# A change to a kernel

A Trainium2 kernel in raw Bass. Each change is traced through the code before it is run; then its result is given, and at the end why.

## The inputs

From the reference program:

~~~python
D_MODEL = 1024
BATCH = 1
SEQ = 256
DEPTH = 2
BLOCK = 128
EPS = 1e-6
NEG = -1e30
MLA_HEADS = 8
MLA_Q_RANK = 256
MLA_KV_RANK = 128
MLA_NOPE = 64
MLA_ROPE = 32
MLA_V = 64
MLA_WIDTH = MLA_HEADS * MLA_V
ROPE_THETA = 10000.0
SWA_HEADS = 8
SWA_KV_HEADS = 2
SWA_GROUP = SWA_HEADS // SWA_KV_HEADS
SWA_HEAD_DIM = 64
SWA_WINDOW = 128
SWA_WIDTH = SWA_HEADS * SWA_HEAD_DIM
SWA_KV_WIDTH = SWA_KV_HEADS * SWA_HEAD_DIM
DIFF_HEADS = 4
DIFF_HEAD_DIM = 64
DIFF_WIDTH = DIFF_HEADS * 2 * DIFF_HEAD_DIM
REL_BUCKETS = 32
REL_MAX_DIST = 128
REL_HEADS = SWA_HEADS + DIFF_HEADS
N_BRANCH = 3
IN_SPLITS = (MLA_Q_RANK, MLA_KV_RANK, MLA_ROPE, MLA_WIDTH,
             SWA_WIDTH, SWA_KV_WIDTH, SWA_KV_WIDTH, SWA_WIDTH,
             DIFF_WIDTH, DIFF_WIDTH, DIFF_WIDTH, DIFF_WIDTH,
             N_BRANCH * D_MODEL)
IN_COLS = sum(IN_SPLITS)
N_EVEN = (DEPTH + 1) // 2
N_ODD = DEPTH // 2
LRU_WIDTH = D_MODEL // 2
LRU_BLOCKS = 8
LRU_BLOCK = LRU_WIDTH // LRU_BLOCKS
TOP_K = 2
def setup_inputs(seed=0):
    out = dict(first_inputs(seed))
    for name, value in second_inputs(seed + 1).items():
        if name != "x":
            out[name + "_2"] = value
    return out
def setup_inputs(seed=0):
    import zlib
    import numpy as np
    out = dict(_drawn_inputs(seed))
    spreads = {}
    factors = {'g_q': 4.65,
     'sink': 8.0,
     'norm_mix_2': 2.936,
     'norm_ffn_2': 2.77,
     'norm_final_2': 8.11,
     'ev_ga_b_2': 8.0,
     'ev_gx_b_2': 8.0,
     'ev_f_b_2': 15.131,
     'od_gate_b_2': 5.156,
     'od_head_norm_2': 4.667}
    for name, (base, spread) in spreads.items():
        noise = np.random.default_rng([zlib.crc32(name.encode()), seed]).standard_normal(out[name].shape)
        drawn = base * np.exp(spread * noise) if base else spread * noise
        out[name] = __import__('jax').numpy.asarray(drawn.astype(out[name].dtype))
    for name, factor in factors.items():
        out[name] = (out[name] * factor).astype(out[name].dtype)
    return out
~~~

## The kernel

This version passes the check below. Parts that the changes do not touch are left out, as marked.

~~~python
from contextlib import ExitStack
import numpy as np
import concourse.bass as bass
from concourse import mybir
F32 = mybir.dt.float32
F32R = mybir.dt.float32r
I32 = mybir.dt.int32
U32 = mybir.dt.uint32
ALU = mybir.AluOpType
ACT = mybir.ActivationFunctionType
AX_X = mybir.AxisListType.X
P = 128
EPS = 1e-6
NEG = -1e30
HEAD = 64
# ... lines 16 to 18 left out
def shape_constants(S):
# ... lines 20 to 44 left out
    before = (j < i)
# ... lines 46 to 50 left out
    return {name: np.ascontiguousarray(a.astype(np.float32)) for name, a in out.items()}
class Ticks:
    def __init__(self, known):
        self.known, self.counts = known, {}
    def tick(self, sem, *step, by=1):
        self.counts[sem.name] = self.counts.get(sem.name, 0) + by
        self.counts[(sem.name, *step)] = self.counts[sem.name]
        return by
    def when(self, sem, *step):
        return self.known.get((sem.name, *step), 1)
def two_blocks(nc, A, C, out, known):
    _, S, D = A["x"].shape
    L = A["w_in"].shape[0]
    KD, NT = D // P, S // P
    FF = A["ev_ffn_w1_2"].shape[2]
    NE, _, FE = A["od_exp_w1_2"].shape[1:]
    SLOT, RING = 2176, 6
    ticks = Ticks(known)
    tick, when = ticks.tick, ticks.when
    ctx = ExitStack()
    dense = ExitStack()
    def sb(name, *shape, dt=F32, within=ctx):
        t = within.enter_context(nc.sbuf_tensor(name, [P, int(np.prod(shape))], dt))[:, :]
        return split(t, *shape)
    def split(t, *shape):
        if len(shape) == 2:
            return t.rearrange("p (a b) -> p a b", b=shape[1])
        if len(shape) == 3:
            return t.rearrange("p (a b c) -> p a b c", b=shape[1], c=shape[2])
# ... lines 80 to 85 stand in the diff
    EHALF, ERING = KD * BLK // 2, 14
    POOL = EHALF * ERING
    PIECE, PIECES = KD * P, 4
    with ExitStack() as over:
        sb("below_hidden", 4096, within=over)
        hidden_hi, hidden_lo = (sb("hidden_" + n, 4, S, dt=F32R, within=over) for n in ("hi", "lo"))
        sb("below_pieces", 10240, within=over)
        piece_hi, piece_lo = (sb("piece_" + n, PIECES, PIECE, dt=F32R, within=over) for n in ("hi", "lo"))
        left_hi, left_lo = (sb("left_" + n, KD, S, dt=F32R, within=over) for n in ("hi", "lo"))
    pool = ctx.enter_context(nc.sbuf_tensor("pool", [P, POOL], F32))[:, :]
    taken = [0]
    def place(*shape):
        n = int(np.prod(shape))
        t = pool[:, taken[0]:taken[0] + n]
        taken[0] += n
        assert taken[0] <= POOL, taken[0]
        return split(t, *shape)
    expert_ring = pool
    ident = sb("ident", P)
    mean = {n: sb(f"mean{n}", P) for n in (1024, 256, 128)}
# ... lines 106 to 111 stand in the diff
    probs = split(sq_flat, 4, NT, S)
    sq = split(sq_flat, KD, S)
    sbias = sb("sbias", 2 * NT * S, within=dense)
    probsT = sb("probsT", 2, NT, S, within=dense)
    zeros_sb = split(sbias, 2 * NT * S)[:, 0:512]
    sbias = split(sbias, 2, NT, S)
    tmp = sb("tmp", 2, S, within=dense)
    dense.close()
    w_hi = [sb(f"w_hi{i}", EHALF, dt=F32R) for i in range(3)]
    w_lo = [sb(f"w_lo{i}", EHALF, dt=F32R) for i in range(3)]
    xe_hi, xe_lo = sb("xe_hi", KD, P, dt=F32R), sb("xe_lo", KD, P, dt=F32R)
    hT_hi, hT_lo = sb("hT_hi", 4, P, dt=F32R), sb("hT_lo", 4, P, dt=F32R)
# ... lines 124 to 134 stand in the diff
    table_up, lines = split(flat[:, 0:12 * 384], 12, 384), flat[:, 4608:5120]
    flip, onehot_sb, window_sb = flat[:, 5120:5248], flat[0:32, 5248:5760], None
    table = place(12, 384)
    z = {b: place(4, S) for b in "abc"}
    o = {"a": z["a"], "b": z["b"], "c": place(4, S)}
    cq_flat = place(3 * S)
    cq = split(cq_flat, 3, S)
    rowsA, rowsB = cq_flat[:, 0:P], cq_flat[:, P:2 * P]
    krope = place(S)
    qn, qr, kn = place(4, S), place(2, S), place(4, S)
    va = place(NT, 512)
# ... lines 146 to 148 left out
    xin = split(xin, NT, D)
# ... lines 150 to 178 left out
    ERING_FIRST = 8
    assert taken[0] <= (ERING_FIRST - 2) * EHALF
    taken[0] = (ERING_FIRST - 2) * EHALF
    gz, go = place(8, S), place(8, S)
    assert taken[0] <= ERING_FIRST * EHALF
# ... lines 184 to 186 left out
    bank = [ctx.enter_context(nc.psum_tensor(f"bank{i}", [P, 512], F32))[:, :] for i in range(8)]
# ... lines 188 to 191 left out
    for name in ("g_pre", "g_post", "b_ada", "norm_mix_2", "norm_ffn_2"):
        vector_rows(name, A[name].rearrange("l (c p) -> (l c) p", p=P), A[name].shape[0] * A[name].shape[1] // P, rowsA)
    vector_rows("norm_final_2", A["norm_final_2"].rearrange("(c p) -> c p", p=P), KD, rowsA)
    NA = rows[-1][3]
    for name in ("g_q", "g_kv", "g_sub", "ev_conv_b_2", "ev_ga_b_2", "ev_gx_b_2", "ev_lambda_2", "od_gate_b_2",
                 "od_head_norm_2", "c"):
        vector_rows(name, A[name].rearrange("l (c p) -> (l c) p", p=P), A[name].shape[0] * A[name].shape[1] // P, rowsB)
    vector_rows("ev_conv_w_2", A["ev_conv_w_2"].rearrange("l t (c p) -> (l t c) p", p=P), 16, rowsB)
# ... lines 200 to 204 left out
    def few(n):
        cursor[0] += n
        assert cursor[0] <= 512
        return small[:, cursor[0] - n:cursor[0]]
    c_act, c_t = few(8), few(8)
    modsum, mod, gain, gpost = few(24), few(24), few(8), few(8)
    sink = few(L * 8)
    rel_bias_sb = few(12)[0:32, :]
    iota8 = few(8)
    lamv, lamp, lame = split(few(4 * L), 4, L), few(2 * L), few(2 * L)
    nlam, gsub = few(L), few(L)
    mx, nmx, den, rden, esink, scl = (split(few(8), 4, 2) for _ in range(6))
    fb, eps = few(1), few(1)
    halfb, nsp = few(8), few(4)
    lru_s, lru_p = few(4), few(4)
    MAXI = NE + 3
    assert 2 * S < 4 * (P + 1)
# ... lines 222 to 227 stand in the diff
    loaded_gla, loaded_moe = sem("loaded_gla"), sem("loaded_moe")
    x_in = sem("x_in")
    lines_out, table_in = sem("lines_out"), sem("table_in")
    slot_loaded = [sem(f"slot_loaded{i}") for i in range(RING)]
    consts_set, rows_ready = sem("consts_set"), sem("rows_ready")
    psum_ready = sem("psum_ready")
    act_step, dve_step = sem("act_step"), sem("dve_step")
    x_ready, h_ready, sq_ready, rstd_ready = sem("x_ready"), sem("h_ready"), sem("sq_ready"), sem("rstd_ready")
    left_hi_ready, left_ready = sem("left_hi_ready"), sem("left_ready")
    piece_hi_ready, piece_ready = sem("piece_hi_ready"), sem("piece_ready")
# ... lines 238 to 252 left out
    tok_ready, loaded_norm = sem("tok_ready"), sem("loaded_norm")
    pos_ready = sem("pos_ready")
    item_products, item_scalar, item_vector = sem("item_products"), sem("item_scalar"), sem("item_vector")
    expert_loaded = [sem(f"expert_loaded{i}") for i in range(ERING)]
    last_scalar, last_products, last_vector = sem("last_scalar"), sem("last_products"), sem("last_vector")
# ... lines 258 to 261 left out
    def item(key, src, shape=None, copies=None):
# ... lines 263 to 266 left out
        at = (n % RING) * SLOT
        tile = split(ring[:, at:at + int(np.prod(shape))], *shape)
# ... lines 269 to 271 left out
    def cols(name, l, a, b, k=None):
        w = A[name][l]
# ... lines 274 to 277 left out
    for l in range(L):
# ... lines 279 to 286 left out
        for key, a, b in edges:
# ... lines 288 to 294 left out
            elif key == "ckv":
# ... lines 296 to 300 left out
            if key == "za1":
# ... lines 302 to 305 left out
                ukv = A["w_ukv"][l].rearrange("p (h d) -> p h d", d=2 * HEAD)
# ... lines 307 to 329 left out
    for i in range(NF + 1):
# ... lines 331 to 333 left out
        if i > 0:
            item(("f2", i - 1), A["ev_ffn_w2_2"][0][256 * i - 256:256 * i].rearrange("(k p) n -> p k n", p=P))
# ... lines 336 to 362 left out
    def psum(eng, *key):
        eng.wait_ge(psum_ready, when(psum_ready, *key))
        return bank[known.get(("bank", *key), 0)]
# ... lines 366 to 372 left out
    SCALE = {"a": float(HEAD + ROPE) ** -0.5, "b": HEAD ** -0.5, "c": HEAD ** -0.5, "f": HEAD ** -0.5}
    def value_cols(b, i):
        if b == "c":
            return 128, i // 2, 0
        return HEAD, i // 2, HEAD * (i % 2)
    CHUNKS = 4
    NBLK = FE // BLK
    halves = []
    for blk in range(NBLK + 1):
        if blk < NBLK:
            halves += [(1, blk, 0), (1, blk, 1), (3, blk, 0), (3, blk, 1)]
        if blk > 0:
            halves += [(2, blk - 1, 0), (2, blk - 1, 1)]
# ... lines 386 to 396 stand in the diff
            if n + 1 < NBLK and q == nth[1, n + 1, 1] + 2:
                steps += [("hT", n)]
        if q == NH - 1:
            steps += [("xe", 0), ("hT", NBLK - 1)]
        return steps
    def span(sem):
        return when(sem, "end") - when(sem, "begin") if known else 0
    def at(sem, i, *step, items=0):
        return i * span(sem) + (when(sem, *step) + items * span(sem))
    scratch = nc.dram_tensor("scratch", (12, 512), F32, kind="Internal").ap()
    block = ctx.enter_context(nc.Block())
    @block.tensor
    def _(pe):
# ... lines 410 to 412 left out
        def claim(group, key, freed_by, *step):
# ... lines 414 to 417 left out
            busy[n] = (freed_by, when(freed_by, *step))
            ticks.counts[("bank", *key)] = n
            return bank[n]
# ... lines 421 to 426 left out
        def chunk(key, group, freed_by, step, K, left, right, cols=S, rows=P, base=0, fresh=None):
            b = claim(group, key, freed_by, *step)
# ... lines 429 to 434 left out
        def mean_square(key, n, scale, tile=sq, first=0):
            b = claim("gemm", ("ms", *key), rstd_ready, *key)
            for k in range(n):
                pe.wait_ge(sq_ready, when(sq_ready, *key, k))
                m = nc.tensor.matmul(b[:, 0:S], mean[scale], tile[:, first + k], start=(k == 0), stop=(k == n - 1))
# ... lines 440 to 518 left out
        def scores(u):
# ... lines 520 to 525 left out
            elif br == "b":
                pe.wait_ge(proj_ready, when(proj_ready, "kb", l, 0))
            elif br == "c":
# ... lines 529 to 532 left out
            for t in range(NT):
                s = b[:, S * t:S * t + S]
                r = slice(HEAD * (i % 2), HEAD * (i % 2) + HEAD)
                tok = slice(P * t, P * t + P)
                if br == "a":
                    nc.tensor.matmul(s, qn[r, i // 2, tok], kn[r, i // 2], start=True, stop=False)
                    r = slice(ROPE * (i % 4), ROPE * (i % 4) + ROPE)
                    m = nc.tensor.matmul(s, qr[r, i // 4, tok], krope[r, :], start=False, stop=True,
                                         tile_position=(r.start, 0))
                elif br == "b":
                    r = slice(HEAD * (i // 4), HEAD * (i // 4) + HEAD)
                    m = nc.tensor.matmul(s, qb[r, i % 4, tok], kb[r, :], start=True, stop=True)
                elif br == "c":
# ... lines 546 to 560 left out
        def values(u):
# ... lines 562 to 564 left out
            at = {"a": HEAD * i, "b": HEAD * (i // 4), "c": P * (i // 2), "f": HEAD * i}[br]
# ... lines 566 to 569 left out
            elif br == "b":
                pe.wait_ge(proj_ready, when(proj_ready, "vb", l))
            elif br == "c":
# ... lines 573 to 576 left out
            for k in range(NT):
                m = nc.tensor.matmul(b[row:row + width, 0:S], v[:, k, at:at + width], pT[:, k],
# ... lines 579 to 721 left out
        for g in range(2):
            for c in range(4):
# ... lines 724 to 726 left out
                for half in range(2):
                    r = slice(HEAD * half, HEAD * half + HEAD)
# ... lines 729 to 734 left out
        def clear_sums():
            for n in range(4):
                if 4 + n in busy:
                    pe.wait_ge(*busy.pop(4 + n))
                nc.tensor.matmul(bank[4 + n], zeros_sb[:, 0:P], zeros_sb, start=True, stop=False,
                                 skip_group_check=True)
        def down(i, j, last):
            w = take_piece(("f2", i), j)
            n = (2 * i + j) % 4
            for c in range(KD):
                m = product(bank[4 + c // 2][:, S * (c % 2):S * (c % 2) + S], [t[:, P * c:P * c + P] for t in w],
# ... lines 746 to 788 left out
        for hd in range(4):
# ... lines 790 to 796 left out
            for t in range(NT):
                tok = slice(P * t, P * t + P)
# ... lines 799 to 806 left out
                for q in range(2):
# ... lines 808 to 816 left out
                    if n < CHUNKS - 1:
                        r = slice(64 * q, 64 * q + 64)
# ... lines 819 to 855 left out
        m.then_inc(psum_ready, wrote("pos"))
        UP = [(0, 1), (2, 3)]
        Y, TB, FREE = (4, 5), 6, 7
        SC = (2, 3, 6, 7)
        def gather():
            for g, n in enumerate((FREE, 2)):
                for c in range(4):
                    for t in range(NT):
                        m = nc.tensor.matmul(bank[n][:, P * c:P * c + P], h_tok[:, t, P * (4 * g + c):P * (4 * g + c) + P],
                                             pick_tok[:, t], start=(t == 0), stop=(t == NT - 1))
                yield g, m
# ... lines 867 to 874 stand in the diff
        pe.wait_ge(route_ready, when(route_ready, "picked"))
        pe.wait_ge(tok_ready, when(tok_ready, "h", NT - 1, 1))
        for g, m in gather():
            m.then_inc(psum_ready, wrote("gather", g))
        pe.wait_ge(consts_set, when(consts_set, "hid"))
        for n in Y:
            m = nc.tensor.matmul(bank[n], hid[:, 0:P], hid, start=True, stop=True)
        m.then_inc(item_products, tick(item_products, by=max(span(item_products), 1)))
        ticks.counts[("item_products", "begin")] = ticks.counts["item_products"]
        count = pe.value_load(item_count[0:1, 0:1].bitcast(I32), min_val=NE, max_val=MAXI)
        with pe.Fori(0, count) as i:
            def weights(q, a):
                pe.wait_ge(item_vector, at(item_vector, i, "lo", q))
                return [split(w[q % 3], a, EHALF // a) for w in (w_hi, w_lo)]
            def up(blk, w, b):
                for half in range(2):
                    q = nth[w, blk, half]
                    hi, lo = weights(q, 4)
                    for k in range(4):
                        c = 4 * half + k
                        m = product(b, (xe_hi[:, c], xe_lo[:, c]), (hi[:, k], lo[:, k]), c == 0, c == KD - 1)
                    m.then_inc(item_products, tick(item_products, "half", q))
            def turn_hidden(blk):
                pe.wait_ge(item_vector, at(item_vector, i, "hid", blk))
                for c in range(4):
                    m = nc.tensor.transpose(bank[TB][:, P * c:P * c + P], hid[:, P * c:P * c + P], ident)
                m.then_inc(item_products, tick(item_products, "turned", blk))
            def down(blk):
                pe.wait_ge(item_vector, at(item_vector, i, "hT", blk))
                for half in range(2):
                    q = nth[2, blk, half]
                    hi, lo = weights(q, 2)
                    for k in range(2):
                        c = 2 * half + k
                        for n in range(2):
                            col = slice(512 * n, 512 * n + 512)
                            m = product(bank[Y[n]], (hT_hi[:, c], hT_lo[:, c]), (hi[:, k, col], lo[:, k, col]),
                                        blk == 0 and c == 0, blk == NBLK - 1 and c == 3)
                    m.then_inc(item_products, tick(item_products, "half", q))
            pe.wait_ge(item_vector, at(item_vector, i, "xe", items=-1))
            for blk in range(NBLK):
                b1, b3 = UP[blk % 2]
                if blk == 1:
                    pe.wait_ge(item_vector, at(item_vector, i, "add", 0))
                up(blk, 1, bank[b1])
                if blk == 1:
                    pe.wait_ge(item_vector, at(item_vector, i, "add", 2))
                if blk > 0:
# ... lines 923 to 929 stand in the diff
                    pe.wait_ge(item_vector, at(item_vector, i, "add", 3))
                    for t in range(NT):
                        m = nc.tensor.transpose(bank[FREE][:, P * t:P * t + P], gate_tok[:, t], ident)
                    m.then_inc(item_products, tick(item_products, "gateT"))
                if blk > 0:
                    down(blk - 1)
            pe.wait_ge(item_scalar, at(item_scalar, i, "gateT"))
            pe.wait_ge(item_vector, at(item_vector, i, "pick"))
            for g, m in gather():
                m.then_inc(item_products, tick(item_products, "gather", g))
# ... lines 940 to 946 stand in the diff
    def _(act):
        def fetch(s, dst, src, **how):
            act.dma_start(dst, src, **how).then_inc(s, tick(s, by=16))
        for dst, ap, n, end in rows:
            base = end - n if dst is rowsA else end - n - NA
            fetch(loaded_rows, dst[base:base + n, :], ap)
        ticks.counts[("loaded_rows", "all")] = ticks.counts["loaded_rows"]
        fetch(loaded_bias, rel_bias_sb, A["rel_bias"])
        fetch(loaded_bias, onehot_sb, C["onehot"])
        fetch(loaded_bias, window_sb, C["window"])
        for n, name in enumerate(("lam_q1", "lam_k1", "lam_q2", "lam_k2")):
            fetch(loaded_bias, lamv[0:HEAD, n], A[name].rearrange("l d -> d l"),
                  allow_slow_non_contiguous=True)
        ticks.counts[("loaded_bias", "all")] = ticks.counts["loaded_bias"]
        fetch(loaded_tables, sink, A["sink"].rearrange("l h -> (l h)").partition_broadcast(P))
        fetch(loaded_tables, fb[0:8, :], A["ev_f_b_2"].rearrange("l h -> h l"), allow_slow_non_contiguous=True)
# ... lines 963 to 969 left out
        nc.scalar.activation(c_t, vec("c", 0, 8), ACT.Tanh, scale=0.5).then_inc(act_step, tick(act_step, "c"))
        def modulation(l, i):
# ... lines 972 to 974 left out
            nc.scalar.activation(modsum[:, 4 * i:4 * i + 4], b[:, 0:4], ACT.Copy)\
# ... lines 976 to 978 left out
        act.dma_start(scratch, lines[0:12, :]).then_inc(lines_out, tick(lines_out, "all", by=16))
# ... lines 980 to 983 left out
        act.dma_start(table_up, shifted).then_inc(table_in, tick(table_in, "all", by=16))
# ... lines 985 to 990 left out
        def piece_upper(n):
# ... lines 992 to 998 left out
            nc.scalar.activation(piece_tiles(n, *src.shape[1:])[0], src, ACT.Copy)\
                .then_inc(piece_hi_ready, tick(piece_hi_ready, n))
        def left_upper(key, k, src, *ready):
            act.wait_ge(*ready)
            nc.scalar.activation(left_hi[:, k], src, ACT.Copy).then_inc(left_hi_ready, tick(left_hi_ready, *key, k))
# ... lines 1004 to 1007 left out
        def copy_out(key, dst, n=S):
            b = psum(act, *key)
            nc.scalar.activation(dst, b[0:dst.shape[0], 0:n], ACT.Copy).then_inc(proj_ready, tick(proj_ready, *key))
        def half_tanh(key, dst):
            b = psum(act, *key)
            nc.scalar.activation(dst, b[:, 0:S], ACT.Tanh, scale=0.5).then_inc(tanh_ready, tick(tanh_ready, *key))
        def exps(u):
# ... lines 1015 to 1017 left out
            src = bank[known.get(("bank", "s", br, l, i), 0)] if br == "a" else None
            for t in range(NT):
                s = src[:, S * t:S * t + S] if br == "a" else sbias[:, n % 2, t]
                m = nc.scalar.activation(probs[:, n % 4, t], s, ACT.Exp, bias=nmx[:, n % 4, t:t + 1],
                                         scale=SCALE["a"] if br == "a" else 1.0, accum_out=den[:, n % 4, t:t + 1])
# ... lines 1023 to 1027 left out
        def turned_out(u):
# ... lines 1029 to 1033 left out
            nc.scalar.activation(probsT[:, n % 2].rearrange("p a b -> p (a b)"), b, ACT.Copy)\
                .then_inc(probT_ready, tick(probT_ready, br, l, i))
        def squared_out(u):
            br, l, i, _ = u
            if br == "c":
# ... lines 1039 to 1041 left out
                nc.scalar.activation(o["c"][:, i // 2], b[:, 0:S], ACT.Copy)\
# ... lines 1043 to 1056 left out
        for l in range(L):
# ... lines 1058 to 1063 left out
            if l == 0:
                for i in range(12):
                    b = psum(act, "table", i)
                    nc.scalar.activation(table[:, i], b[:, 0:384], ACT.Copy)\
# ... lines 1068 to 1098 left out
            for j in range(2):
                b = psum(act, "vc", l, j)
                nc.scalar.activation(vc[:, :, 256 * j:256 * j + 256], b.rearrange("p (t n) -> p t n", t=NT), ACT.Copy)\
# ... lines 1102 to 1109 left out
            for c in range(KD):
                b = psum(act, "out", l, c)
                nc.scalar.activation(sq[:, c], b[:, 0:S], ACT.Square, scale=0.5)\
                    .then_inc(sq_ready, tick(sq_ready, "post", l, c))
                nc.scalar.activation(yo[:, c], b[:, 0:S], ACT.Copy, scale=0.5)\
# ... lines 1115 to 1127 left out
        for g, name in enumerate(("ev_ga_w_2", "ev_gx_w_2")):
            for half in range(2):
                fetch(loaded_block2, lru_w[HEAD * half:HEAD * half + HEAD, g],
                      A[name][0].rearrange("(c a) i j -> a i c j", a=2)[half])
        ticks.counts[("loaded_block2", "all")] = ticks.counts["loaded_block2"]
        for i, (name, dst) in enumerate((("xr", conv[:, :, 3:3 + S]), ("yr", yr), ("qf", qf), ("kf", kf))):
# ... lines 1134 to 1136 left out
            if name == "xr":
                act.wait_ge(clog_ready, when(clog_ready, "abs"))
                nc.scalar.activation(tmp[0:8, 0], tmp[0:8, 0], ACT.Exp, scale=-1.0)\
                    .then_inc(lru_act, tick(lru_act, "fexp"))
                act.wait_ge(lru_dve, when(lru_dve, "lam_abs"))
                nc.scalar.activation(lru_p, lru_p, ACT.Exp, scale=-1.0).then_inc(lru_act, tick(lru_act, "lam"))
# ... lines 1143 to 1145 left out
        for j in range(2):
            b = psum(act, "vf", j)
            nc.scalar.activation(vf[:, :, 256 * j:256 * j + 256], b.rearrange("p (t n) -> p t n", t=NT), ACT.Copy)\
# ... lines 1149 to 1152 left out
        for g in range(2):
            for c in range(4):
                b = psum(act, "lru", g, c)
                nc.scalar.activation((rg, ig)[g][:, c], b[:, 0:S], ACT.Tanh, scale=0.5,
# ... lines 1157 to 1161 left out
        nc.scalar.activation(conv[:, :, 0:S], conv[:, :, 0:S], ACT.Tanh, scale=float(np.sqrt(2.0 / np.pi)))\
            .then_inc(lru_act, tick(lru_act, "gelu"))
        act.wait_ge(lru_dve, when(lru_dve, "under_root"))
        nc.scalar.activation(ug, ug, ACT.Sqrt, scale=-1.0).then_inc(lru_act, tick(lru_act, "root"))
# ... lines 1166 to 1176 left out
        for p in range(UP, piece_no[("gq",), 0]):
            (name, *i), j = pieces[p]
            if name == "f3":
                n = 2 * i[0] + j
                b = bank[known.get(("bank", "up", i[0], j), 0)]
# ... lines 1182 to 1193 left out
        fetch(loaded_gla, w2lr[0:16, :], A["od_gate_w2_2"][0])
# ... lines 1195 to 1201 left out
        def values_out(j):
            b = psum(act, "gv", j)
            nc.scalar.activation(gv[:, :, 256 * j:256 * j + 256], b.rearrange("p (t n) -> p t n", t=NT), ACT.Copy)\
# ... lines 1205 to 1213 left out
        nc.scalar.activation(kintra, kintra, ACT.Exp, scale=-1.0).then_inc(gla_act, tick(gla_act, "exp"))
        act.wait_ge(gla_dve, when(gla_dve, "one"))
        nc.scalar.activation(kintra, kintra, ACT.Ln).then_inc(gla_act, tick(gla_act, "ln"))
        for hd in range(4):
            act.wait_ge(gla_dve, when(gla_dve, "b", hd))
            nc.scalar.activation(qdec[:, hd], glog[:, hd], ACT.Exp).then_inc(gla_act, tick(gla_act, "eb", hd))
            nc.scalar.activation(kintra[:, hd], glog[:, hd], ACT.Exp, scale=-1.0)\
                .then_inc(gla_act, tick(gla_act, "enb", hd))
            nc.scalar.activation(decay[:, hd], glog[:, hd, 63:256:64], ACT.Exp).then_inc(gla_act, tick(gla_act, "decay", hd))
            for n in range(CHUNKS):
                nc.scalar.activation(kstate[:, hd, 64 * n:64 * n + 64], glog[:, hd, 64 * n:64 * n + 64], ACT.Exp,
                                     scale=-1.0, bias=glog[:, hd, 64 * n + 63:64 * n + 64])\
# ... lines 1226 to 1228 left out
        for hd in range(4):
            b = psum(act, "kst", hd)
            nc.scalar.activation(kstate_t[:, hd].rearrange("p a b -> p (a b)"), b[:, 0:S], ACT.Copy)\
# ... lines 1232 to 1235 left out
            for e in range(2):
# ... lines 1237 to 1239 left out
                nc.scalar.activation(go[:, 2 * hd + e], b[:, 0:S], ACT.Copy).then_inc(gla_act, tick(gla_act, "o", hd, e))
            root("gla", hd, slot=hd)
        squares(("ffn", 1), KD, x, lambda k: (x_ready, when(x_ready, "odout", k)))
        root("ffn", 1)
        act.wait_ge(psum_ready, when(psum_ready, "ms", "ffn", 1))
        fetch(loaded_moe, before, C["before"])
        fetch(loaded_moe, iota, C["iota"])
        ticks.counts[("loaded_moe", "all")] = ticks.counts["loaded_moe"]
        for name, dst in (("h", h_tok), ("x", acc)):
            for t in range(NT):
                for g in range(2):
                    b = psum(act, name + "tok", t, g)
                    nc.scalar.activation(dst[:, t, 512 * g:512 * g + 512], b, ACT.Copy)\
# ... lines 1253 to 1259 stand in the diff
            m = nc.scalar.activation(xe_hi[:, 4 * g:4 * g + 4].rearrange("p a b -> p (a b)"), bank[GB[g]], ACT.Copy)
            if g == 0:
                m.then_inc(route_act, tick(route_act, "xe0"))
        m.then_inc(item_scalar, tick(item_scalar, by=max(span(item_scalar), 1)))
        ticks.counts[("item_scalar", "begin")] = ticks.counts["item_scalar"]
        act.wait_ge(route_ready, when(route_ready, "items"))
        count = act.value_load(item_count[0:1, 0:1].bitcast(I32), min_val=NE, max_val=MAXI)
# ... lines 1267 to 1274 stand in the diff
                act.wait_ge(item_products, at(item_products, i, "half", q - 3) if q >= 3 else
# ... lines 1276 to 1285 stand in the diff
                    elif step == "hT":
                        act.wait_ge(item_products, at(item_products, i, "turned", n))
                        nc.scalar.activation(hT_hi.rearrange("p a b -> p (a b)"), bank[6], ACT.Copy)\
# ... lines 1289 to 1295 stand in the diff
                            act.wait_ge(item_products, at(item_products, i, "gather", g))
# ... lines 1297 to 1302 stand in the diff
            nc.scalar.activation(h_tok[:, t], acc[:, t], ACT.Square, accum_out=ssum[:, t:t + 1])\
                .then_inc(last_scalar, tick(last_scalar, "square", t))
        act.wait_ge(last_scalar, when(last_scalar, "square", NT - 1))
        nc.scalar.activation(ssum, ssum, ACT.Sqrt, scale=1.0 / D, bias=eps).then_inc(last_scalar, tick(last_scalar, "root"))
    @block.vector
    def _(dve):
        V = nc.vector
        def link(m):
            m.then_inc(dve_step, tick(dve_step))
            dve.wait_ge(dve_step, ticks.counts["dve_step"])
        def bank_of(*key):
            return bank[known.get(("bank", *key), 0)]
# ... lines 1315 to 1365 left out
        for l in range(L):
            link(V.tensor_tensor(nlam[:, l:l + 1], lame[:, 2 * l + 1:2 * l + 2], lame[:, 2 * l:2 * l + 1], ALU.subtract))
# ... lines 1368 to 1422 left out
        def output(u):
# ... lines 1424 to 1428 left out
            r = slice(row, row + width)
# ... lines 1430 to 1506 left out
        def piece_lower(n):
# ... lines 1508 to 1511 left out
            hi, lo = piece_tiles(n, *src.shape[1:])
            V.tensor_tensor(lo, src, hi.bitcast(F32), ALU.subtract).then_inc(piece_ready, tick(piece_ready, n))
            freed_at[where[pieces[n][0]]] = (piece_ready, ticks.counts["piece_ready"])
        def left_lower(key, k, src):
            dve.wait_ge(left_hi_ready, when(left_hi_ready, *key, k))
            V.tensor_tensor(left_lo[:, k], src, left_hi[:, k].bitcast(F32), ALU.subtract)\
# ... lines 1518 to 1578 left out
        link(V.scalar_tensor_tensor(tmp[0:8, 1], clog[0:8, 2], 0.0, tmp[0:8, 0], ALU.min, ALU.subtract))
# ... lines 1580 to 1619 left out
        for p in range(UP, piece_no[("gq",), 0]):
            (name, *i), j = pieces[p]
            if name == "f3":
# ... lines 1623 to 1631 left out
                V.tensor_tensor(hidden_lo[:, n % 4], hidden[:, n % 4], hidden_hi[:, n % 4].bitcast(F32), ALU.subtract)\
                    .then_inc(hidden_ready, tick(hidden_ready, "parts", i, j))
            piece_lower(p + PIECES)
        def add_sums(name, *key):
            dve.wait_ge(psum_ready, when(psum_ready, *key))
            for c in range(KD):
                V.tensor_tensor(x[:, c], bank[4 + c // 2][:, S * (c % 2):S * (c % 2) + S], x[:, c], ALU.add)\
# ... lines 1639 to 1649 left out
        link(V.scalar_tensor_tensor(kstate, glog, 0.0, kintra, ALU.min, ALU.subtract))
# ... lines 1651 to 1698 left out
        for t in range(NT):
# ... lines 1700 to 1702 left out
            m = V.tensor_tensor(route[:, 8 + t, 0:1], route[:, 2 + t, 1:2], route[:, 2 + t, 0:1], ALU.subtract)
        m.then_inc(route_ready, tick(route_ready, "diff"))
        dve.wait_ge(route_act, when(route_act, "exp"))
        second_id = few(1)
# ... lines 1707 to 1731 left out
        for t in range(NT):
            link(V.tensor_scalar(gate_tok[:, t], iota, item_pos[:, t, 0:1], item_gate[:, t, 0:1], ALU.is_equal, ALU.mult))
        second, rank, mine, part = route[:, 0], route[:, 1], route[:, 2], route[:, 3]
        V.tensor_scalar(second, b[:, 16:24], float(P), None, ALU.is_gt)\
# ... lines 1736 to 1738 left out
        link(V.tensor_scalar(part[:, 0:1], rank[:, 7:8], float(NE), None, ALU.add))
        link(V.tensor_copy(item_count.bitcast(I32), part[:, 0:1]))
        link(V.tensor_tensor(rank, rank, second, ALU.subtract))
        link(V.tensor_copy(item_expert[:, 0:NE].bitcast(I32), iota8))
        for j in range(MAXI - NE):
            link(V.scalar_tensor_tensor(mine, rank, float(j), second, ALU.is_equal, ALU.mult))
            for t in range(NT):
                link(V.scalar_tensor_tensor(part, item_pos[:, t, 0:NE], float(-P), mine, ALU.add, ALU.mult))
                link(V.tensor_reduce(item_pos[:, t, NE + j:NE + j + 1], part, AX_X, ALU.add))
                link(V.tensor_tensor(part, item_gate[:, t, 0:NE], mine, ALU.mult))
                link(V.tensor_reduce(item_gate[:, t, NE + j:NE + j + 1], part, AX_X, ALU.add))
# ... lines 1750 to 1756 stand in the diff
        for g in range(2):
            dve.wait_ge(*((route_act, when(route_act, "xe0")) if g == 0 else (item_scalar, when(item_scalar, "begin"))))
            m = V.tensor_tensor(xe_lo[:, 4 * g:4 * g + 4].rearrange("p a b -> p (a b)"), bank[GB[g]],
                                xe_hi[:, 4 * g:4 * g + 4].rearrange("p a b -> p (a b)").bitcast(F32), ALU.subtract)
        m.then_inc(item_vector, tick(item_vector, by=max(span(item_vector), 1)))
        ticks.counts[("item_vector", "begin")] = ticks.counts["item_vector"]
        dve.wait_ge(tok_ready, when(tok_ready, "x", NT - 1, 1))
        count = dve.value_load(item_count[0:1, 0:1].bitcast(I32), min_val=NE, max_val=MAXI)
        def add(r, sem):
# ... lines 1766 to 1771 stand in the diff
                V.tensor_tensor(w_lo[q % 3], ring_slot(q),
                                w_hi[q % 3].bitcast(F32), ALU.subtract).then_inc(item_vector, tick(item_vector, "lo", q))
                for step, n in after(q):
                    if step == "add":
                        for r in range(4):
                            dve.wait_ge(item_products, at(item_products, i, "scatter", r))
                            add(r, item_vector)
                    elif step == "hid":
                        dve.wait_ge(item_scalar, at(item_scalar, i, "silu", n))
                        V.tensor_tensor(hid, hid, bank[2 * (n % 2) + 1], ALU.mult)\
                            .then_inc(item_vector, tick(item_vector, "hid", n))
                    elif step == "hT":
                        dve.wait_ge(item_scalar, at(item_scalar, i, "hT", n))
# ... lines 1785 to 1790 stand in the diff
                        dve.wait_ge(item_products, at(item_products, i, "gateT"))
                        for t in range(NT):
                            m = V.tensor_scalar(gate_tok[:, t], iota, item_pos[:, t, bass.ds(i + 1, 1)],
                                                item_gate[:, t, bass.ds(i + 1, 1)], ALU.is_equal, ALU.mult)
                        m.then_inc(item_vector, tick(item_vector, "pick"))
                    elif step == "xe":
                        for g in range(2):
                            dve.wait_ge(item_scalar, at(item_scalar, i, "xe", g))
                            m = V.tensor_tensor(xe_lo[:, 4 * g:4 * g + 4].rearrange("p a b -> p (a b)"), bank[GB[g]],
                                                xe_hi[:, 4 * g:4 * g + 4].rearrange("p a b -> p (a b)").bitcast(F32),
# ... lines 1801 to 1806 stand in the diff
        dve.wait_ge(last_scalar, when(last_scalar, "root"))
        V.reciprocal(ssum, ssum).then_inc(last_vector, tick(last_vector, "rstd"))
        dve.wait_ge(last_vector, when(last_vector, "rstd"))
        dve.wait_ge(loaded_norm, when(loaded_norm))
        for t in range(NT):
            V.scalar_tensor_tensor(acc[:, t], acc[:, t], ssum[:, t:t + 1], norm_row, ALU.mult, ALU.mult)\
                .then_inc(last_vector, tick(last_vector, "out", t))
    @block.gpsimd
    def _(pool_engine):
        pool_engine.wait_ge(vecs_ready, when(vecs_ready, "c_act"))
        pool_engine.wait_ge(psum_ready, when(psum_ready, "mod", 0, ADA_VECTOR - 1))
        G = nc.gpsimd
        for l in range(1, L):
            for i in range(6):
                if i > 0:
                    pool_engine.wait_ge(psum_ready, when(psum_ready, "mod", l, i - 1))
                for a in range(2):
# ... lines 1824 to 1831 left out
                    for half in (4, 2):
                        pool_engine.wait_ge(ada1_step, ticks.counts["ada1_step"])
                        G.tensor_tensor(ada_product[:, 0:half], ada_product[:, 0:half], ada_product[:, half:2 * half],
# ... lines 1835 to 1839 left out
    def _(sp):
        sp.dma_start(xin, A["x"][0].rearrange("(t p) d -> p t d", p=P)).then_inc(x_in, tick(x_in, "x", by=16))
        sp.dma_start(ident, C["ident"]).then_inc(x_in, tick(x_in, "ident", by=16))
        w13 = {w: A[f"od_exp_w{w}_2"].rearrange("l e (a k p) f -> (l e) a p k f", a=2, p=P) for w in (1, 3)}
        w2 = A["od_exp_w2_2"].rearrange("l e (a k p) n -> (l e) a p k n", k=2, p=P)
        def load(e, q):
            w, blk, half = halves[q]
            dst = ring_slot(q)
            if w == 2:
                src, dst = w2[e, 2 * blk + half], split(dst, 2, D)
            else:
                src, dst = w13[w][e, half][:, :, BLK * blk:BLK * blk + BLK], split(dst, 4, BLK)
            sp.dma_start(dst, src).then_inc(expert_loaded[q % ERING], 16)
        sp.wait_ge(loaded_rows, when(loaded_rows, "all"))
        for n, (_, copies) in enumerate(stream):
            if n >= RING:
                sp.wait_ge(*freed_at[n - RING])
            for tile, src in copies:
                sp.dma_start(tile, src).then_inc(slot_loaded[n % RING], 16)
        sp.wait_ge(psum_ready, when(psum_ready, "ms", "gla", 3))
        for q in range(ERING - 2):
            load(0, q)
        sp.wait_ge(psum_ready, when(psum_ready, "odout", KD - 1))
        for q in range(ERING - 2, ERING):
            load(0, q)
        sp.wait_ge(route_ready, when(route_ready, "items"))
        count = sp.value_load(item_count[0:1, 0:1].bitcast(I32), min_val=NE, max_val=MAXI)
        def expert(i):
            return sp.value_load(item_expert[0:1, bass.ds(i, 1)].bitcast(I32), min_val=0, max_val=NE - 1)
        with sp.Fori(0, count - 1) as i:
            e, following = expert(i), expert(i + 1)
            for q in range(NH):
                sp.wait_ge(item_vector, at(item_vector, i, "lo", q))
                if q + ERING < NH:
                    load(e, q + ERING)
                else:
                    load(following, q + ERING - NH)
        e = expert(count - 1)
# ... lines 1878 to 1883 stand in the diff
        sp.wait_ge(stored, ticks.counts["stored"])
    ctx.close()
    return ticks.counts
_INS = ['x', 'c', 'w_ada', 'b_ada', 'g_pre', 'g_post', 'w_in', 'g_q', 'w_uq', 'g_kv', 'w_ukv', 'sink', 'lam_q1',
        'lam_k1', 'lam_q2', 'lam_k2', 'g_sub', 'w_o_mla', 'w_o_swa', 'w_o_diff', 'w_out', 'rel_bias', 'norm_mix_2',
        'norm_ffn_2', 'norm_final_2', 'ev_w_in_2', 'ev_conv_w_2', 'ev_conv_b_2', 'ev_ga_w_2', 'ev_ga_b_2',
        'ev_gx_w_2', 'ev_gx_b_2', 'ev_lambda_2', 'ev_f_b_2', 'ev_w_out_2', 'ev_ffn_w1_2', 'ev_ffn_w3_2',
        'ev_ffn_w2_2', 'od_w_in_2', 'od_gate_w2_2', 'od_gate_b_2', 'od_head_norm_2', 'od_w_out_2', 'od_router_2',
        'od_exp_w1_2', 'od_exp_w3_2', 'od_exp_w2_2']
def kernel(**inputs):
    import concourse.bacc as bacc
# ... lines 1895 to 1898 left out
    for _ in range(3):
        nc = bacc.Bacc("TRN2", target_bir_lowering=False, num_devices=1)
        A = {n: nc.dram_tensor(f"in_{n}", a.shape, mybir.dt.from_np(a.dtype), kind="ExternalInput").ap()
             for n, a in arrays.items()}
        C = {n: nc.dram_tensor(f"const_{n}", a.shape, F32, kind="ExternalInput").ap() for n, a in constants.items()}
        out = nc.dram_tensor("out", arrays["x"].shape, F32, kind="ExternalOutput").ap()
        known = two_blocks(nc, A, C, out, known)
    feeds = {f"in_{n}": a for n, a in arrays.items()} | {f"const_{n}": a for n, a in constants.items()}
    r = run_bass_kernel_spmd(nc, [feeds], core_ids=[0])
    return r.results[0]["out"]
~~~

## The check

Each version is built for the chip and then run in the instruction-level simulator with its race detector on. The run must end, and the outputs must be finite and agree with the reference within bounds. A version can fail by a data race, a semaphore race, a deadlock, NaN or inf, wrong values, a read of memory that it has not written, or a refusal by the build. The simulator fills memory that was never written with NaN and refuses most reads of bytes that still belong to an earlier tile.

## Change 1, to the kernel above

~~~diff
--- before.py
+++ after.py
@@ -80,6 +80,8 @@
         return t
     def sem(name):
         return ctx.enter_context(nc.semaphore(name))
+    with ExitStack() as under:
+        y_hi, y_lo = (sb("y_" + n, D, dt=F32R, within=under) for n in ("hi", "lo"))
     x = sb("x", KD, S)
     h = sb("h", KD, S)
     BLK = 512
@@ -106,6 +108,9 @@
     vecs = sb("vecs", 192)
     small = sb("small", 512)
     ones_sb = sb("ones", P)
+    with ExitStack() as under:
+        sb("below_slots", 2 * NT * P, within=under)
+        slots = sb("slots", S, dt=F32R, within=under)
     rstd = sb("rstd", 4, S)
     ring = sb("ring", RING * SLOT, within=dense)
     sq_flat = sb("sq", KD * S, within=dense)
@@ -124,11 +129,10 @@
     hid = sb("hid", BLK)
     h_tok = sb("h_tok", NT, D)
     acc = h.rearrange("p a b -> p (a b)").rearrange("p (t d) -> p t d", t=NT)
-    x_flat = x.rearrange("p a b -> p (a b)")
-    norm_row, y_sb = x_flat[:, 0:D], x_flat[:, D:2 * D]
+    norm_row = pool[:, 0:D]
     rstd_flat = rstd.rearrange("p a b -> p (a b)")
     pick_tok, gate_tok = split(rstd_flat[:, 0:NT * P], NT, P), split(rstd_flat[:, NT * P:2 * NT * P], NT, P)
-    gateT = rstd_flat[:, 2 * NT * P:3 * NT * P]
+    gate_sink = rstd_flat[:, 3 * NT * P:4 * NT * P]
     before, iota = mean[256], mean[128]
     flat = place(3 * KD * S)
     gates = split(flat, 24, S)
@@ -222,6 +226,7 @@
     route = split(few(16 * 8), 16, 8)
     item_pos, item_gate = split(few(NT * (MAXI + 1)), NT, MAXI + 1), split(few(NT * (MAXI + 1)), NT, MAXI + 1)
     item_expert, item_count = few(MAXI + 1), few(1)
+    slot_gate = few(1)
     ssum = few(2)
     loaded_rows, loaded_bias, loaded_tables = sem("loaded_rows"), sem("loaded_bias"), sem("loaded_tables")
     loaded_block2 = sem("loaded_block2")
@@ -386,11 +391,12 @@
     NH = len(halves)
     assert NH % 3 == 0 and NH % ERING == 0
     nth = {hf: q for q, hf in enumerate(halves)}
+    NORM_AT = NH - ERING_FIRST
     def ring_slot(q):
         n = (q + ERING_FIRST) % ERING
         return expert_ring[:, EHALF * n:EHALF * n + EHALF]
     def after(q):
-        steps = []
+        steps = [("y", 0)] * (q == 1)
         for n in range(NBLK):
             if q == nth[3, n, 1] + 2:
                 steps += [("add", 0)] * (n == 0) + [("hid", n)] + [("gateT", 0)] * (n == 1) + [("pick", 0)] * (n == 2)
@@ -867,8 +873,10 @@
         def scatter():
             for r, n in enumerate(SC):
                 t, half = divmod(r, 2)
-                yield r, nc.tensor.matmul(bank[n], gateT[:, P * t:P * t + P], y_sb[:, 512 * half:512 * half + 512],
-                                          start=True, stop=True)
+                for part in (y_hi, y_lo):
+                    m = nc.tensor.matmul(bank[n], slots[:, P * t:P * t + P], part[:, 512 * half:512 * half + 512],
+                                         start=part is y_hi, stop=part is y_lo)
+                yield r, m
         for n in range(8):
             if n in busy:
                 pe.wait_ge(*busy[n])
@@ -923,7 +931,7 @@
                     turn_hidden(blk - 1)
                 up(blk, 3, bank[b3])
                 if blk == 0:
-                    pe.wait_ge(item_scalar, at(item_scalar, i, "y"))
+                    pe.wait_ge(item_vector, at(item_vector, i, "y"))
                     for r, m in scatter():
                         m.then_inc(item_products, tick(item_products, "scatter", r))
                 if blk == 1:
@@ -940,7 +948,7 @@
             turn_hidden(NBLK - 1)
             down(NBLK - 1)
         ticks.counts[("item_products", "end")] = ticks.counts["item_products"]
-        pe.wait_ge(last_scalar, when(last_scalar, "y"))
+        pe.wait_ge(last_vector, when(last_vector, "y"))
         for r, m in scatter():
             m.then_inc(last_products, tick(last_products, r))
     @block.scalar
@@ -1253,7 +1261,6 @@
                         .then_inc(tok_ready, tick(tok_ready, name, t, g))
         act.wait_ge(route_ready, when(route_ready, "diff"))
         nc.scalar.activation(route[:, 8:10, 1:2], route[:, 8:10, 0:1], ACT.Exp).then_inc(route_act, tick(route_act, "exp"))
-        act.dma_start(norm_row, A["norm_final_2"].partition_broadcast(P)).then_inc(loaded_norm, tick(loaded_norm, by=16))
         GB = (7, 2)
         for g in range(2):
             psum(act, "gather", g)
@@ -1267,8 +1274,8 @@
         def copy_results(sem, wait, *step):
             act.wait_ge(*wait)
             for n in range(2):
-                m = nc.scalar.activation(y_sb[:, 512 * n:512 * n + 512], bank[4 + n], ACT.Copy)
-            m.then_inc(sem, tick(sem, *step))
+                nc.scalar.activation(y_hi[:, 512 * n:512 * n + 512], bank[4 + n], ACT.Copy, scale=slot_gate)\
+                    .then_inc(sem, tick(sem, *step, n))
         with act.Fori(0, count) as i:
             for q, (w, blk, half) in enumerate(halves):
                 act.wait_ge(expert_loaded[q % ERING], i * (16 * NH // ERING) + 16 * (q // ERING + 1))
@@ -1276,10 +1283,11 @@
                             at(item_products, i, "half", q - 3 + NH, items=-1))
                 nc.scalar.activation(w_hi[q % 3], ring_slot(q), ACT.Copy)\
                     .then_inc(item_scalar, tick(item_scalar, "hi", q))
-                if q == 1:
-                    copy_results(item_scalar, (item_products, at(item_products, i, "half", NH - 1, items=-1)), "y")
                 for step, n in after(q):
-                    if step == "hid":
+                    if step == "y":
+                        act.wait_ge(item_scalar, at(item_scalar, i, "gateT", items=-1))
+                        copy_results(item_scalar, (item_products, at(item_products, i, "half", NH - 1, items=-1)), "y")
+                    elif step == "hid":
                         act.wait_ge(item_products, at(item_products, i, "half", nth[3, n, 1]))
                         nc.scalar.activation(hid, bank[2 * (n % 2)], ACT.Silu)\
                             .then_inc(item_scalar, tick(item_scalar, "silu", n))
@@ -1289,7 +1297,7 @@
                             .then_inc(item_scalar, tick(item_scalar, "hT", n))
                     elif step == "gateT":
                         act.wait_ge(item_products, at(item_products, i, "gateT"))
-                        nc.scalar.activation(gateT, bank[7][:, 0:S], ACT.Copy)\
+                        nc.scalar.activation(gate_sink, bank[7][:, 0:S], ACT.Copy, accum_out=slot_gate)\
                             .then_inc(item_scalar, tick(item_scalar, "gateT"))
                     elif step == "xe":
                         for g in range(2):
@@ -1297,6 +1305,7 @@
                             nc.scalar.activation(xe_hi[:, 4 * g:4 * g + 4].rearrange("p a b -> p (a b)"), bank[GB[g]],
                                                  ACT.Copy).then_inc(item_scalar, tick(item_scalar, "xe", g))
         ticks.counts[("item_scalar", "end")] = ticks.counts["item_scalar"]
+        act.wait_ge(item_scalar, at(item_scalar, count, "gateT", items=-1))
         copy_results(last_scalar, (item_products, at(item_products, count, "half", NH - 1, items=-1)), "y")
         for t in range(NT):
             act.wait_ge(last_vector, when(last_vector, "add", 2 * t + 1))
@@ -1750,7 +1759,8 @@
             link(V.tensor_tensor(part, iota8, mine, ALU.mult))
             link(V.tensor_reduce(second_id, part, AX_X, ALU.add))
             link(V.tensor_copy(item_expert[:, NE + j:NE + j + 1].bitcast(I32), second_id))
-        link(V.memset(gateT, 0.0))
+        link(V.tensor_scalar(slots, gate_tok.rearrange("p a b -> p (a b)"), 2.0, None, ALU.is_gt))
+        link(V.memset(slot_gate, 0.0))
         V.memset(hid, 0.0).then_inc(consts_set, tick(consts_set, "hid"))
         m = V.memset(item_expert[:, MAXI:MAXI + 1].bitcast(I32), 0).then_inc(route_ready, tick(route_ready, "items"))
         GB = (7, 2)
@@ -1766,6 +1776,13 @@
             t, half = divmod(r, 2)
             a = acc[:, t, 512 * half:512 * half + 512]
             V.tensor_tensor(a, bank[(2, 3, 6, 7)[r]], a, ALU.add).then_inc(sem, tick(sem, "add", r))
+        def lower_results(sem, wait):
+            for n in range(2):
+                dve.wait_ge(*wait(n))
+                half = slice(512 * n, 512 * n + 512)
+                m = V.scalar_tensor_tensor(y_lo[:, half], bank[4 + n], slot_gate, y_hi[:, half].bitcast(F32), ALU.mult,
+                                           ALU.subtract)
+            m.then_inc(sem, tick(sem, "y"))
         with dve.Fori(0, count) as i:
             for q, (w, blk, half) in enumerate(halves):
                 dve.wait_ge(item_scalar, at(item_scalar, i, "hi", q))
@@ -1785,6 +1802,11 @@
                         V.tensor_tensor(hT_lo.rearrange("p a b -> p (a b)"), bank[6],
                                         hT_hi.rearrange("p a b -> p (a b)").bitcast(F32), ALU.subtract)\
                             .then_inc(item_vector, tick(item_vector, "hT", n))
+                    elif step == "y":
+                        lower_results(item_vector, lambda n: (item_scalar, at(item_scalar, i, "y", n)))
+                    elif step == "gateT":
+                        dve.wait_ge(item_scalar, at(item_scalar, i, "gateT"))
+                        V.tensor_scalar(slots, gate_sink, 0.0, None, ALU.is_gt)                            .then_inc(item_vector, tick(item_vector, "slots"))
                     elif step == "pick":
                         for t in range(NT):
                             V.tensor_scalar(pick_tok[:, t], iota, item_pos[:, t, bass.ds(i + 1, 1)], None, ALU.is_equal)
@@ -1801,6 +1823,7 @@
                                                 ALU.subtract)
                         m.then_inc(item_vector, tick(item_vector, "xe"))
         ticks.counts[("item_vector", "end")] = ticks.counts["item_vector"]
+        lower_results(last_vector, lambda n: (last_scalar, when(last_scalar, "y", n)))
         for r in range(4):
             dve.wait_ge(last_products, when(last_products, r))
             add(r, last_vector)
@@ -1878,6 +1901,8 @@
         for q in range(NH - ERING):
             sp.wait_ge(item_vector, at(item_vector, count, "lo", q, items=-1))
             load(e, q + ERING)
+        sp.wait_ge(item_vector, at(item_vector, count, "lo", NORM_AT, items=-1))
+        sp.dma_start(norm_row, A["norm_final_2"].partition_broadcast(P)).then_inc(loaded_norm, tick(loaded_norm, by=16))
         for t in range(NT):
             sp.wait_ge(last_vector, when(last_vector, "out", t))
             sp.dma_start(out[0, P * t:P * t + P, :], acc[:, t]).then_inc(stored, tick(stored, by=16))
~~~

### Trace

1. Hunks in order.
   - `y_hi`, `y_lo` (1024 f32r each) are allocated and released just before `x`, which has 2048 floats.
   - `slots` (256) is placed 512 floats into the bytes `rstd` then takes.
   - `norm_row` moves to `pool[:, 0:D]`; `gateT` and `y_sb` go; `gate_sink` is the last 256 floats of `rstd`.
   - `slot_gate = few(1)`; `NORM_AT`; `after(1)` gains `("y", 0)`.
   - PE: scatter uses two matmuls per bank and waits on `item_vector`/`last_vector` "y".
   - ACT: the norm DMA goes; `copy_results` scales by `slot_gate` and ticks per n; the "gateT" step writes `gate_sink` with `accum_out=slot_gate`.
   - DVE: initial `slots` and `slot_gate`, `lower_results`, new "y" and "gateT" steps.
   - SP: norm DMA after the last loads.

2. Aliases. KD=8 and S=256, so `x` is 2048 floats, exactly `y_hi` plus `y_lo`. `rstd` is 1024 floats: pick 0:256, gate 256:512, `slots` 512:768, `gate_sink` 768:1024. They are disjoint. The release-then-reuse form is the one `hidden_hi` and `left_hi` already use under `over`. `small` gains one column; with L=2 and NE=8 the printed `few` calls add up to about 400, under 512.

3. Are `x`'s old contents still wanted when `y_hi` is first written? ACT reaches item 0's "y" after the "xtok" copies, each waiting on its bank, so the transposes of `x` are complete. DVE writes `y_lo` after `dve.wait_ge(tok_ready, when(tok_ready, "x", NT - 1, 1))`. Later sums go to `acc`, over `h`. No printed line reads `x` after that.

4. Does the scatter still compute the same thing? Formerly the product was gateT[slot, token] times y[slot, d]. Now `slots` is gateT > 0, and `slot_gate` is the row sum of gateT from the accumulator. A slot belongs to one token with a nonzero gate, since positions are ranks, so the sum is that gate plus zeros. Padding items have all gates 0, so `slots` and `slot_gate` are 0. Two matmuls add `y_hi` and `y_lo` in one bank, start on the first and stop on the second; 0 and 1 are exact in f32r. Softmax gates are positive, so `is_gt` 0 loses none. The accumulator must overwrite, not add: `den[:, n % 4, ...]` is reused over units through the same output, with no reset visible in the printed lines.

5. Which item's gate does "y" use? The gates transposed at blk 1 of item i are those of item i, because pick at n == 2 of item i-1 wrote them with index `i + 1`, and item 0's were set before the loop. "y" at q=1 of item i+1 handles the results of item i, before item i+1's "gateT" at q=9. `slot_gate` and `slots` are both item i's. Consistent.

6. First trip. `link(V.memset(slot_gate, 0.0))` precedes the "items" increment, which ACT awaits before the loop. Banks 4 and 5 hold `hid` times `hid`, zero, before `item_products` "begin". For i=0 the wait `at(..., "half", NH - 1, items=-1)` is begin + k - span with begin = span, hence k, positive and at most span, so it needs "begin". The "gateT" wait is met likewise. `y_hi` = 0, `y_lo` = 0, and `slots` is `gate_tok` > 2.0, zero; `gate_tok` was written by linked instructions. No uninitialised byte enters the matmul.

7. Does ACT read `slot_gate` stale after its own accumulator write? The Trainium skill's VectorE page reports an accumulator output read stale by the next ScalarE operation without a semaphore. Here `act.wait_ge(item_scalar, at(item_scalar, i, "gateT", items=-1))` stands in between, and before the final copy there is the same wait with `count`. Closed.

8. PSUM: ACT reads bank 4, increments "y",0, then reads bank 5 while DVE reads bank 4; those are different banks, and DVE takes bank 5 only after "y",1. By the Trainium skill's PSUM page, two readers of one bank would collide, so this per-n tick matters. PE next writes banks 4 and 5 in `down(0)`, after `item_vector` "hT",0, which DVE issues at q=7, after "y" at q=1. Bank 7 is read only by ACT at "gateT"; PE rewrites it in `gather` after `item_scalar` "gateT". Scatter's banks 2 and 7 were released by the "xe" wait, 3 and 6 by earlier DVE steps.

9. Write-after-read. `y_hi`: PE's scatter of item i precedes "half" NH-1 of item i, which ACT awaits. `y_lo`: DVE waited for all four "scatter" ticks in "add". `slots`: the same waits come before the "gateT" step. `gate_sink` and `slot_gate`: ACT rewrites them only after PE's "gateT", which waited on "add",3 of that item, later in DVE than the previous `slots` write and this item's "y". PE's scatter waits on `item_vector` "y", which follows the previous item's "slots". All ordered.

10. Deadlock? With halves 0..9 = (1,0,0),(1,0,1),(3,0,0),(3,0,1),(1,1,0),(1,1,1),(3,1,0),(3,1,1),(2,0,0),(2,0,1):
    - DVE at q=1 does lo 1, then waits "y", which needs ACT's hi 1 and the previous item's last half only.
    - PE runs halves 0 to 3, waits "y", scatters; DVE adds at q=5.
    - At q=9 ACT waits for PE's "gateT", which follows half 7 and "add",3; DVE waits for ACT's "gateT" after lo 9. PE's `down(0)` needs lo 8, lo 9 and "hT",0, all issued before that.
    
    No cycle. Middle trips repeat this. On the last, PE waits `last_vector` "y", DVE waits `last_scalar` "y",n, and ACT waits its own gateT and PE's last half.

11. Does the norm row hit a live ring slot? The asserts require NH to be a multiple of 42 (6·NBLK halves, divisible by 14). Then (NORM_AT + 8) % 14 = NH % 14 = 0, so half NH-8 sits in slot 0, which holds `pool[:, 0:2048]`. Its lo in the last item follows hi by DVE's wait, so both reads are finished before the DMA. The next half in that slot would be NH+6, never loaded for the last item. DVE awaits `loaded_norm` before reading `norm_row`.

12. Operands. `scale=slot_gate` is a [128,1] pointer, allowed. `scalar_tensor_tensor` takes one PSUM and one SBUF tensor, and computes bank·gate − `y_hi`. The three matmul operands are f32r, written as f32r by ACT or DVE. Moving width is 512, one bank. `item_scalar` and `item_vector` are still raised by a single engine, and `span` absorbs the added ticks over three builds.

13. Weighing: no fault found. The riskiest access is DVE's read of banks 4 and 5 next to ACT's, closed by `dve.wait_ge(*wait(n))` on the per-half tick and by PE's later "hT" wait. The residue is the left-out lines on ranks and gates. The forecast is a pass.

Verdict before the run: it passes the check (chance of passing: 85 in 100).

### Result

The version passed the check. It also gave the right result on a Trainium2 chip.

## Why change 1 passed

A near version failed with a data race:

~~~text
PsumBankConflict: PSUM bank conflict (core 0): DVE READ(bank7) and the earlier Activation READ(bank7) both use PSUM bank 7, partitions 0-31, and nothing orders them: the earlier instruction is Activation instruction #815 and engine DVE is only synchronized with Activation instructions through #814.
Prior Instruction I-8895 : ACT Activation wait:S[item_products]>=R[Activation_tmp_8892] out=[dt.float32@rstd_set+768:[[1024, 128], [1, 256]], dt.float32@small_set+395:[[512, 128], [1, 1]]] in=[dt.float32@bank7_set:[[512, 128], [1, 256]], 0, 1, 0] func=ActivationFunctionType.Copy  update:S[item_scalar]++1
[cut]
~~~

From that version to this one:

~~~diff
--- before.py
+++ after.py
@@ -1806,9 +1806,10 @@
                         lower_results(item_vector, lambda n: (item_scalar, at(item_scalar, i, "y", n)))
                     elif step == "gateT":
-                        dve.wait_ge(item_products, at(item_products, i, "gateT"))
-                        V.tensor_scalar(slots, bank[7][:, 0:S], 0.0, None, ALU.is_gt)
+                        dve.wait_ge(item_scalar, at(item_scalar, i, "gateT"))
+                        V.tensor_scalar(slots, gate_sink, 0.0, None, ALU.is_gt)                            .then_inc(item_vector, tick(item_vector, "slots"))
                     elif step == "pick":
                         for t in range(NT):
                             V.tensor_scalar(pick_tok[:, t], iota, item_pos[:, t, bass.ds(i + 1, 1)], None, ALU.is_equal)
+                        dve.wait_ge(item_products, at(item_products, i, "gateT"))
                         for t in range(NT):
                             m = V.tensor_scalar(gate_tok[:, t], iota, item_pos[:, t, bass.ds(i + 1, 1)],
~~~

The place most easily broken is bank 7 after PE's "gateT" transposes. Two engines need the result: ACT sums it into `slot_gate`, and DVE turns it into the 0/1 mask `slots`.

ACT alone reads the bank, with `nc.scalar.activation(gate_sink, bank[7][:, 0:S], ACT.Copy, accum_out=slot_gate)`. DVE then runs `dve.wait_ge(item_scalar, at(item_scalar, i, "gateT"))` and reads the SBUF copy: `V.tensor_scalar(slots, gate_sink, 0.0, None, ALU.is_gt)`.

The near version had DVE wait on `item_products` "gateT", the same PE increment that releases ACT, and read `bank[7][:, 0:S]` itself. The message names that pair: DVE READ(bank7) and Activation instruction #815, whose outputs are `rstd_set+768` (`gate_sink`) and `small_set+395` (`slot_gate`), with DVE synchronized only through #814.

The deciding rule is that two engines may not access one PSUM bank in the same quadrant at once, reads included. The message enforces it and the Trainium skill's PSUM page states it, so they agree; that page measures ScalarE-read with VectorE-read as an error with mostly wrong data. The near version on a chip: not run.

In the kernel before the change, ACT was the only reader of these transposes. DVE's "gateT" wait there only guarded the rewrite of `gate_tok`.

The trace in hindsight. Step 8 decided it, with "Bank 7 is read only by ACT at "gateT"": that is the pair the near version raced on. Step 9 ordered the reuse of `gate_sink` behind PE's "gateT" and "add",3. The message's offsets 768 and 395 match step 2's `gate_sink` range and its count of about 400. Step 4 rested on left-out lines for positive gates, unique ranks and empty padding items, and on an inference that the accumulator overwrites. The simulator pass supports these for the tested inputs, and the right result on the chip supports them there.

To carry over. When a change gives a PSUM result a second consumer on another engine, check that the second waits for the first reader, for example on its own increment, or reads an SBUF copy behind it. A shared wait on the producer orders neither reader against the other.
